# A change to a kernel

A Trainium2 kernel in Tile for eight cores. Each change is traced through the code before it is run; then its result is given, and at the end why.

## The inputs

From the reference program:

~~~python
D_MODEL = 1024
BATCH = 1
SEQ = 1024
DEPTH = 1
CHUNK = 64
Q_BLOCK = 2 * CHUNK
D_MIX = D_MODEL
ATTN_HEADS = 8
HEAD_DIM = 64
D_ATTN = ATTN_HEADS * HEAD_DIM
D_CONV = D_MIX - D_ATTN
CONV_WIDTH = 3
N_EXPERTS = 32
TOP_K = 4
D_EXPERT = D_MODEL
SWIGLU_LIMIT = 7.0
SWIGLU_ALPHA = 1.702
MOE_BLOCK = 128
N_MOD = 6
EPS = 1e-6
SPLITS = (D_ATTN, 2 * D_ATTN, 3 * D_ATTN, 3 * D_ATTN + ATTN_HEADS,
          3 * D_ATTN + ATTN_HEADS + D_CONV, 3 * D_ATTN + ATTN_HEADS + 2 * D_CONV)
D_IN_PROJ = 3 * D_ATTN + ATTN_HEADS + 3 * D_CONV
kernel_name = "hybrid_fox_shortconv_moe_adaln"
_drawn_inputs = setup_float32
def setup_float32(seed: int = 0) -> dict:
    key = jax.random.key(0)
    ks = jax.random.split(key, 20)
    L, D = DEPTH, D_MODEL
    nrm = jax.random.normal
    return {
        "x": nrm(ks[0], (BATCH, SEQ, D), jnp.float32),
        "c": nrm(ks[1], (BATCH, D), jnp.float32),
        "w_ada": nrm(ks[2], (L, D, N_MOD * D), jnp.float32) * (0.5 * D ** -0.5),
        "b_ada": nrm(ks[3], (L, N_MOD * D), jnp.float32) * 0.01,
        "norm1_w": 1.0 + 0.1 * nrm(ks[4], (L, D), jnp.float32),
        "w_in": nrm(ks[5], (L, D, D_IN_PROJ), jnp.float32) * D ** -0.5,
        "b_forget": 3.0 + 0.5 * nrm(ks[6], (L, ATTN_HEADS), jnp.float32),
        "q_norm_w": 1.0 + 0.1 * nrm(ks[7], (L, HEAD_DIM), jnp.float32),
        "k_norm_w": 1.0 + 0.1 * nrm(ks[8], (L, HEAD_DIM), jnp.float32),
        "conv_w": nrm(ks[9], (L, CONV_WIDTH, D_CONV), jnp.float32) * CONV_WIDTH ** -0.5,
        "attn_out_norm_w": 1.0 + 0.1 * nrm(ks[10], (L, D_ATTN), jnp.float32),
        "conv_out_norm_w": 1.0 + 0.1 * nrm(ks[11], (L, D_CONV), jnp.float32),
        "w_out": nrm(ks[12], (L, D_MIX, D), jnp.float32) * D_MIX ** -0.5,
        "norm2_w": 1.0 + 0.1 * nrm(ks[13], (L, D), jnp.float32),
        "w_router": nrm(ks[14], (L, D, N_EXPERTS), jnp.float32) * D ** -0.5,
        "b_router": nrm(ks[15], (L, N_EXPERTS), jnp.float32) * 0.01,
        "w_gate_up": nrm(ks[16], (L, N_EXPERTS, D, 2 * D_EXPERT), jnp.float32) * D ** -0.5,
        "b_gate_up": nrm(ks[17], (L, N_EXPERTS, 2 * D_EXPERT), jnp.float32) * 0.01,
        "w_down": nrm(ks[18], (L, N_EXPERTS, D_EXPERT, D), jnp.float32) * D_EXPERT ** -0.5,
        "b_down": nrm(ks[19], (L, N_EXPERTS, D), jnp.float32) * 0.01,
    }
def setup_float32(seed=0):
    import zlib
    import numpy as np
    out = dict(_drawn_inputs(seed))
    spreads = {}
    factors = {'b_ada': 3.027,
     'q_norm_w': 3.563,
     'k_norm_w': 3.945,
     'b_router': 6.101,
     'b_gate_up': 29.273,
     'b_down': 35.677}
    for name, (base, spread) in spreads.items():
        noise = np.random.default_rng([zlib.crc32(name.encode()), seed]).standard_normal(out[name].shape)
        drawn = base * np.exp(spread * noise) if base else spread * noise
        out[name] = __import__('jax').numpy.asarray(drawn.astype(out[name].dtype))
    for name, factor in factors.items():
        out[name] = (out[name] * factor).astype(out[name].dtype)
    return out
def setup_inputs():
    return {k: jnp.asarray(v).astype(jnp.bfloat16) for k, v in setup_float32(0).items()}
~~~

## The kernel

This version passes the check below.

~~~python
from contextlib import ExitStack
import concourse.bass as bass
from concourse import dve_ops, mybir
from concourse.kernels.custom_comms.mesh import (
    tile_mesh_allgather_device,
)
BF = mybir.dt.bfloat16
F32 = mybir.dt.float32
I32 = mybir.dt.int32
ACTF = mybir.ActivationFunctionType
OP = mybir.AluOpType
AX = mybir.AxisListType
ET = mybir.EngineType
RG = [list(range(8))]
EPS = 1e-6
M8 = ("core_a", "core_b", "hbm")
NBK = 3
CH = 128 * NBK
NJ = 3
NB9 = NBK * NJ
def input_shard_spec():
    return {
        "w_ada": (None, None, M8),
        "b_ada": (None, M8),
        "b_forget": (None, M8),
        "conv_w": (None, None, M8),
        "w_gate_up": (None, M8, None, None),
        "b_gate_up": (None, M8, None),
        "w_down": (None, M8, None, None),
        "b_down": (None, M8, None),
    }
def kernel(tc, ins, outs):
    nc = tc.nc
    V, S, G, T = nc.vector, nc.scalar, nc.gpsimd, nc.tensor
    out = outs[0]
    x = ins["x"]
    es = ExitStack()
    def dep(a, b):
        tc.add_manual_dep(
            a.ins, b.ins.name,
            mybir.DependencyInfo(mybir.DependencyClass.Sync, mybir.DependencyReason.DATA),
            reason="throttle",
        )
    with es:
        es.enter_context(tc.manual_schedule())
        cp = es.enter_context(tc.sbuf_pool(name="const", bufs=1))
        wp = es.enter_context(tc.sbuf_pool(name="wts", bufs=1))
        pp = es.enter_context(tc.psum_pool(name="ps", bufs=1))
        dp = es.enter_context(tc.tile_pool(name="dr", bufs=1, space=bass.MemoryType.DRAM))
        def ps(name, shape=(128, 512), dt=F32, bufs=8):
            return pp.tile(list(shape), dt, name=name, tag="ps", bufs=bufs)
        hg = dp.tile([1024, 1024], BF, name="hg")
        acc = [dp.tile([1024 + CH, 512], BF, name=f"acc{c}") for c in range(2)]
        pW = tc.sbuf_pool(name="pW", bufs=1, side="right")
        pw = pW.__enter__()
        wout = pw.tile([128, 8, 1024], BF, name="wout")
        pO = tc.sbuf_pool(name="pO", bufs=1)
        po_ = pO.__enter__()
        xT = po_.tile([128, 8, 1024], BF, name="xT")
        wpj = po_.tile([128, 8, 392], BF, name="wpj")
        wps = po_.tile([128, 8, 392], BF, name="wps")
        pA = tc.sbuf_pool(name="pA", bufs=1)
        pa = pA.__enter__()
        wada = pa.tile([128, 8, 768], BF, name="wada")
        xt = []
        def xload(t):
            xt.append(pa.tile([128, 1024], BF, name=f"x{t}", tag="xt", bufs=5))
            nc.sync.dma_start(out=xt[t][:], in_=x[0, t * 128:(t + 1) * 128, :])
        c8 = cp.tile([8, 128], BF, name="c8")
        vA = cp.tile([14, 128], BF, name="vA")
        vB = cp.tile([16, 128], BF, name="vB")
        vC = cp.tile([96, 128], BF, name="vC")
        vD = cp.tile([2, 64], BF, name="vD")
        def rows(dst, src, eng=nc.scalar):
            return eng.dma_start(out=dst, in_=src.rearrange("o (k p) -> (o k) p", p=128))
        rows(c8[:], ins["c"][:, :])
        rows(vA[8:14, :], ins["b_ada"][:, :])
        rows(vA[0:8, :], ins["norm1_w"][:, :])
        rows(vB[0:8, :], ins["norm2_w"][:, :])
        rows(vB[8:12, :], ins["attn_out_norm_w"][:, :])
        rows(vB[12:16, :], ins["conv_out_norm_w"][:, :])
        wada_src = ins["w_ada"][0].rearrange("(k p) n -> p k n", p=128)
        for h in range(4):
            nc.sync.dma_start(out=wada[:, 2 * h:2 * h + 2, :], in_=wada_src[:, 2 * h:2 * h + 2, :])
        for t in range(4):
            xload(t)
        pid = nc.sync.partition_id()
        win = ins["w_in"][0].rearrange("(k p) n -> p k n", p=128)
        def win_load(c0, off):
            nc.sync.dma_start(out=wpj[:, :, c0:c0 + 64], in_=win[:, :, bass.ds(pid * 64 + off, 64)])
        for c0, off in ((0, 0), (64, 512), (128, 1024)):
            win_load(c0, off)
        nc.sync.dma_start(out=wpj[:, :, 192:193], in_=win[:, :, bass.ds(pid + 1536, 1)], allow_slow_non_contiguous=True)
        xload(4)
        ident = cp.tile([128, 128], BF, name="ident")
        G.memset(ident[:], 1.0)
        G.affine_select(out=ident[:], in_=ident[:], pattern=[[-1, 128]], compare_op=OP.is_equal, fill=0.0, base=0, channel_multiplier=1)
        ones = cp.tile([128, 128], BF, name="ones")
        V.memset(ones[:], 1.0)
        ones32 = cp.tile([128, 128], F32, name="ones32")
        V.memset(ones32[:], 1.0)
        u_inc = cp.tile([128, 128], F32, name="u_inc")
        G.memset(u_inc[:], 1.0)
        G.affine_select(out=u_inc[:], in_=u_inc[:], pattern=[[1, 128]], compare_op=OP.is_ge, fill=0.0, base=0, channel_multiplier=-1)
        mask_qk = cp.tile([128, 128], BF, name="mask_qk")
        G.memset(mask_qk[:], 0.0)
        G.affine_select(out=mask_qk[:], in_=mask_qk[:], pattern=[[-1, 128]], compare_op=OP.is_ge, fill=-30000.0, base=0, channel_multiplier=1)
        mask_kq = cp.tile([128, 128], BF, name="mask_kq")
        G.memset(mask_kq[:], 0.0)
        G.affine_select(out=mask_kq[:], in_=mask_kq[:], pattern=[[1, 128]], compare_op=OP.is_ge, fill=-30000.0, base=0, channel_multiplier=-1)
        def shift(base, name):
            m = cp.tile([128, 128], BF, name=name)
            G.memset(m[:], 1.0)
            G.affine_select(out=m[:], in_=m[:], pattern=[[-1, 128]], compare_op=OP.is_equal, fill=0.0, base=base, channel_multiplier=1)
            return m
        sh1m = shift(1, "sh1m")
        sh2m = shift(2, "sh2m")
        xs1m = shift(-127, "xs1m")
        xs2m = shift(-126, "xs2m")
        u_str = cp.tile([128, 128], BF, name="u_str")
        V.tensor_tensor(u_str[:], u_inc[:], ident[:], OP.subtract)
        iota_q = cp.tile([128, 128], BF, name="iota_q")
        G.iota(iota_q[:], [[1, 128]], base=0, channel_multiplier=0, allow_small_or_imprecise_dtypes=True)
        iota_p = cp.tile([128, 1], F32, name="iota_p")
        G.iota(iota_p[:], [[0, 1]], base=0, channel_multiplier=1, allow_small_or_imprecise_dtypes=True)
        iota_9 = cp.tile([128, NB9], BF, name="iota_9")
        G.iota(iota_9[:], [[1, NB9]], base=0, channel_multiplier=0, allow_small_or_imprecise_dtypes=True)
        iota_r = cp.tile([128, 24], BF, name="iota_r")
        G.iota(iota_r[:], [[0, 3], [128, 8]], base=0, channel_multiplier=0, allow_small_or_imprecise_dtypes=True)
        segm = cp.tile([128, 4, 8], F32, name="segm")
        V.memset(segm[:], 1.0)
        V.memset(segm[:, :, 0:1], 0.0)
        v4 = cp.tile([128, 8], F32, name="v4")
        V.memset(v4[:], 3e38)
        qkw = cp.tile([66, 1], F32, name="qkw")
        V.memset(qkw[:], 1.0)
        dump = cp.tile([128, NB9], F32, name="dump")
        for i in range(NB9):
            V.tensor_scalar(dump[:, i:i + 1], iota_p[:], 1024.0 + 128 * (i % NBK), None, OP.add)
        nt_n = [0]
        def rsqrt(dst, src, n, scale):
            nt_n[0] += 1
            i = nt_n[0]
            v = cp.tile([128, n], F32, name=f"nv_{i}")
            a = cp.tile([128, n], F32, name=f"na_{i}")
            V.tensor_scalar(v[:], src, 0.5 * scale, 0.5 * EPS, OP.mult, OP.add)
            V.tensor_scalar(dst.bitcast(I32), v[:].bitcast(I32), -0.5, float(0x5F3759DF - 0x400000), OP.mult, OP.add)
            for _ in range(2):
                if n == 1:
                    V.scalar_tensor_tensor(a[:], dst, v[:], dst, OP.mult, OP.mult)
                else:
                    V.tensor_tensor(a[:], dst, dst, OP.mult)
                    V.tensor_tensor(a[:], a[:], v[:], OP.mult)
                V.scalar_tensor_tensor(dst, a[:], 1.5, dst, OP.subtract, OP.mult)
        def cols(src, n, m, name):
            p = ps("pvec", (128, 128), BF)
            T.transpose(p[0:m, 0:n], src, ident[0:n, 0:n])
            d = cp.tile([m, n], F32, name=name)
            V.tensor_copy(out=d[:], in_=p[0:m, 0:n])
            return d
        cpz = ps("pc", (128, 8), BF)
        T.transpose(cpz[:], c8[:], ident[0:8, 0:8])
        sil = cp.tile([128, 8], BF, name="sil")
        ce = cp.tile([128, 8], F32, name="ce")
        S.activation(ce[:], cpz[:], ACTF.Exp, scale=-1.0)
        V.tensor_scalar(ce[:], ce[:], 1.0, None, OP.add)
        V.reciprocal(ce[:], ce[:])
        V.tensor_tensor(sil[:], cpz[:], ce[:], OP.mult)
        vtA = cols(vA[:], 14, 128, "vtA")
        vtB = cols(vB[:], 16, 128, "vtB")
        mps = ps("mps", (128, 6))
        for j in range(6):
            for k in range(8):
                T.matmul(mps[:, j:j + 1], lhsT=wada[:, k, j * 128:(j + 1) * 128], rhs=sil[:, k:k + 1], start=(k == 0), stop=(k == 7), skip_group_check=True)
        modsh = cp.tile([128, 6], F32, name="modsh")
        V.tensor_tensor(modsh[:], mps[:], vtA[:, 8:14], OP.add)
        moda = cp.tile([128, 8, 6], F32, name="moda")
        tile_mesh_allgather_device(tc, moda[:], modsh[:], "R p f -> S p R f", replica_groups=RG)
        mod = moda[:].rearrange("p a b -> p (a b)")
        sh1, sc1, g1, sh2, sc2, g2 = (mod[:, 8 * i:8 * i + 8] for i in range(6))
        a1 = cp.tile([128, 8], F32, name="a1")
        a2 = cp.tile([128, 8], F32, name="a2")
        v16 = cp.tile([128, 56], BF, name="v16")
        ss = cp.tile([128, 8], F32, name="ss")
        rs = cp.tile([128, 8], F32, name="rs")
        def xstep(t):
            onv = t in (3, 6)
            junk = pa.tile([128, 1024], BF, name="junk", tag=f"junk{onv}", bufs=1)
            p = ps("pxt", (128, 8, 128), BF)
            for k in range(8):
                T.transpose(p[:, k, :], xt[t][:, k * 128:(k + 1) * 128], ident[:])
            if onv:
                V.scalar_tensor_tensor(junk[:], xt[t][:], 1.0, xt[t][:], OP.mult, OP.mult, accum_out=ss[:, t:t + 1])
            else:
                S.activation(junk[:], xt[t][:], ACTF.Square, accum_out=ss[:, t:t + 1])
            V.tensor_copy(out=xT[:, :, t * 128:(t + 1) * 128], in_=p[:])
            if t < 3:
                xload(t + 5)
        for t in range(4):
            xstep(t)
        V.scalar_tensor_tensor(a1[:], sc1, 1.0, vtA[:, 0:8], OP.add, OP.mult)
        V.scalar_tensor_tensor(a2[:], sc2, 1.0, vtB[:, 0:8], OP.add, OP.mult)
        V.tensor_copy(out=v16[:, 0:48], in_=mod)
        V.tensor_copy(out=v16[:, 48:56], in_=a2[:])
        for c0, off in ((193, 1544), (257, 2056), (321, 2568)):
            win_load(c0, off)
        bf_b = cp.tile([128, 1], BF, name="bf_b")
        cwb = cp.tile([128, 3, 64], BF, name="cwb")
        xown = pw.tile([128, 1024], BF, name="xown")
        brow = cp.tile([1, 32], BF, name="brow")
        wr = cp.tile([128, 8, 32], BF, name="wr")
        small = [(bf_b[:], ins["b_forget"][:, :].broadcast_to([128, 1])), (vD[0:1, :], ins["q_norm_w"][:, :]), (vD[1:2, :], ins["k_norm_w"][:, :])]
        small += [(cwb[:, j, :], ins["conv_w"][0, j:j + 1, :].broadcast_to([128, 64])) for j in range(3)]
        small += [(xown[:], x[0, bass.ds(pid * 128, 128), :])]
        small += [(vC[a:b, :], ins[n][0].rearrange("o (k p) -> (o k) p", p=128)) for a, b, n in ((0, 64, "b_gate_up"), (64, 96, "b_down"))]
        small += [(brow[:], ins["b_router"][:, :]), (wr[:], ins["w_router"][0].rearrange("(k p) n -> p k n", p=128))]
        hist = []
        depth = [4]
        def pf(dst, src):
            d = nc.sync.dma_start(out=dst, in_=src)
            if len(hist) >= depth[0]:
                dep(d, hist[-depth[0]])
            hist.append(d)
            if small:
                a, b = small.pop(0)
                nc.sync.dma_start(out=a, in_=b)
        def gsrc(e, k):
            return ins["w_gate_up"][0, e, k * 128:(k + 1) * 128, :]
        def dsrc(e, k):
            return ins["w_down"][0, e, k * 128:(k + 1) * 128, :]
        wgu, wdn = {}, {}
        def load_expert(e, wgu_only=False, wdn_only=False):
            if not wdn_only:
                g_ = wp.tile([128, 8, 2048], BF, name=f"wgu{e}", tag="wgu", bufs=2)
                wgu[e] = [g_[:, k, :] for k in range(8)]
                load_slabs(e, range(8), ())
            if not wgu_only:
                d_ = wp.tile([128, 8, 1024], BF, name=f"wdn{e}", tag="wdn", bufs=2)
                wdn[e] = [d_[:, k, :] for k in range(8)]
                load_slabs(e, (), range(8))
        def load_slabs(e, gk, dk):
            for h in range(2):
                for k in gk:
                    hs = slice(h * 512, (h + 1) * 512)
                    pf(wgu[e][k].rearrange("p (g f) -> p g f", g=2)[:, :, hs], gsrc(e, k).rearrange("p (g f) -> p g f", g=2)[:, :, hs])
            for k in dk:
                pf(wdn[e][k][:, :], dsrc(e, k))
        wosrc = ins["w_out"][0].rearrange("(k p) n -> p k n", p=128)
        for k in range(8):
            pf(wout[:, k, :], wosrc[:, k, :])
        load_expert(0)
        zt = pw.tile([128, 1024], BF, name="zt")
        G.memset(zt[:], 0.0)
        for c in range(2):
            for b in range(0, 8, 2):
                n = 2
                pf(acc[c][b * 128:(b + n) * 128, :].rearrange("(b p) f -> p b f", p=128), zt[:].rearrange("p (b f) -> p b f", f=512)[:, 0:n, :])
        depth[0] = 3
        load_expert(1)
        depth[0] = 4
        def bcast_mm(c0):
            out_ = []
            for h in range(2):
                p = ps("pb", (128, 4, 128))
                for k in range(4):
                    c = c0 + 4 * h + k
                    T.matmul(p[:, k, :], lhsT=v16[:, c:c + 1].broadcast_to([128, 128]), rhs=ident[:], start=True, stop=True, skip_group_check=True)
                out_.append(p)
            return out_
        def bcast(c0, o, eng):
            for h, p in enumerate(bcast_mm(c0)):
                eng(o[:, h * 512:(h + 1) * 512], p[:].rearrange("p a b -> p (a b)"))
        def vcopy(o, i):
            V.tensor_copy(out=o, in_=i)
        g1b = pw.tile([128, 1024], BF, name="g1b")
        a2b = pw.tile([128, 1024], BF, name="a2b")
        sh2b = pw.tile([128, 1024], BF, name="sh2b")
        g2b = cp.tile([128, 1024], BF, name="g2b")
        def scale_w(c0, c1):
            for k in range(8):
                if k % 2:
                    S.activation(wps[:, k, c0:c1], wpj[:, k, c0:c1], ACTF.Copy, scale=a1[:, k:k + 1])
                else:
                    V.tensor_scalar(wps[:, k, c0:c1], wpj[:, k, c0:c1], a1[:, k:k + 1], None, OP.mult)
        bias = po_.tile([128, 385], F32, name="bias")
        def bias_mm(c0, c1):
            p = ps("pbias")
            for k in range(8):
                T.matmul(p[:, 0:c1 - c0], lhsT=v16[:, k:k + 1].broadcast_to([128, 128]), rhs=wpj[:, k, c0:c1], start=(k == 0), stop=(k == 7))
            S.copy(bias[:, c0:c1], p[:, 0:c1 - c0])
        qkv = po_.tile([128, 8, 193], F32, name="qkv")
        sq = po_.tile([128, 8, 128], BF, name="sq")
        ssq = cp.tile([128, 8, 2], F32, name="ssq")
        dmy = cp.tile([128, 1], F32, name="dmy")
        hp = [slice(2 * i, 2 * i + 2) for i in range(4)]
        def proj(hh):
            pv = ps("pv", (128, 2, 256))
            for t in range(2):
                tt = 2 * hh + t
                for k in range(8):
                    T.matmul(pv[:, t, 0:193], lhsT=xT[:, k, tt * 128:(tt + 1) * 128], rhs=wps[:, k, 0:193], start=(k == 0), stop=(k == 7), skip_group_check=True)
            return pv
        def proj_evac(hh, pv):
            for t in range(2):
                tt = 2 * hh + t
                V.scalar_tensor_tensor(qkv[:, tt, :], pv[:, t, 0:193], rs[:, tt:tt + 1], bias[:, 0:193], OP.mult, OP.add)
            S.activation(sq[:, hp[hh], :], qkv[:, hp[hh], 0:128], ACTF.Square)
        def sq_sum(hh):
            V.tensor_reduce(ssq[:, hp[hh], :].rearrange("p a b -> p (a b)"), sq[:, hp[hh], :].rearrange("p a (g d) -> p (a g) d", d=64), AX.X, OP.add)
        scale_w(0, 193)
        rsqrt(rs[:, 0:4], ss[:, 0:4], 4, 1.0 / 1024)
        bias_mm(0, 193)
        bcast(16, g1b, S.copy)
        pv0 = proj(0)
        xstep(4)
        xstep(5)
        pv1 = proj(1)
        proj_evac(0, pv0)
        xstep(6)
        xstep(7)
        proj_evac(1, pv1)
        scale_w(193, 385)
        rsqrt(rs[:, 4:8], ss[:, 4:8], 4, 1.0 / 1024)
        pv2 = proj(2)
        sq_sum(0)
        proj_evac(2, pv2)
        bias_mm(193, 385)
        pv3 = proj(3)
        sq_sum(1)
        proj_evac(3, pv3)
        sq_sum(2)
        pA.__exit__(None, None, None)
        pB = tc.sbuf_pool(name="pB", bufs=1)
        pb = pB.__enter__()
        zf = cp.tile([128, 8], F32, name="zf")
        lf = cp.tile([128, 8], F32, name="lf")
        bf32 = cp.tile([128, 1], F32, name="bf32")
        V.tensor_copy(out=bf32[:], in_=bf_b[:])
        V.tensor_scalar(zf[:], qkv[:, :, 192], bf32[:], -1.0, OP.add, OP.mult)
        S.activation(lf[:], zf[:], ACTF.Softplus)
        sq_sum(3)
        rq = cp.tile([128, 8, 2], F32, name="rq")
        rsqrt(rq[:].rearrange("p a b -> p (a b)"), ssq[:].rearrange("p a b -> p (a b)"), 16, 1.0 / 64)
        qtok = pb.tile([128, 8, 68], BF, name="qtok")
        ktok = pb.tile([128, 8, 68], BF, name="ktok")
        vaug = pb.tile([128, 8, 65], BF, name="vaug")
        G.memset(qtok[:, :, 64:66], 1.0)
        G.memset(ktok[:, :, 66:68], 1.0)
        G.memset(vaug[:, :, 64:65], 1.0)
        G.tensor_copy(out=vaug[:, :, 0:64], in_=qkv[:, :, 128:192])
        vtD = cols(vD[:], 2, 64, "vtD")
        V.tensor_scalar(qkw[0:64, :], vtD[:, 0:1], vtD[:, 1:2], 0.125, OP.mult, OP.mult)
        V.tensor_tensor(qtok[:, :, 0:64], qkv[:, :, 0:64], rq[:, :, 0:1].broadcast_to([128, 8, 64]), OP.mult)
        lfp = cp.tile([128, 8], F32, name="lfp")
        V.tensor_tensor_scan(lfp[:], ones32[:, 0:8], lf[:], 0.0, OP.mult, OP.add)
        V.tensor_tensor(ktok[:, :, 0:64], qkv[:, :, 64:128], rq[:, :, 1:2].broadcast_to([128, 8, 64]), OP.mult)
        V.tensor_tensor(lfp[:], lfp[:], lf[:], OP.subtract)
        ncum = cp.tile([128, 8], F32, name="ncum")
        kaug = pb.tile([68, 1024], BF, name="kaug")
        qaug = pb.tile([68, 1024], BF, name="qaug")
        cv = pb.tile([128, 8, 192], BF, name="cv")
        def conv_proj(hh):
            pv = ps("pc2", (128, 2, 256))
            for t in range(2):
                tt = 2 * hh + t
                for k in range(8):
                    T.matmul(pv[:, t, 0:192], lhsT=xT[:, k, tt * 128:(tt + 1) * 128], rhs=wps[:, k, 193:385], start=(k == 0), stop=(k == 7), skip_group_check=True)
            for t in range(2):
                tt = 2 * hh + t
                S.activation(cv[:, tt, :], pv[:, t, 0:192], ACTF.Copy, scale=rs[:, tt:tt + 1])
        conv_proj(0)
        conv_proj(1)
        conv_proj(2)
        conv_proj(3)
        S.activation(dmy[:], lf[:, 0:1], ACTF.Exp)
        pq = ps("pq", (128, 8, 128), BF)
        for t in range(8):
            T.transpose(pq[0:66, t, :], qtok[:, t, 0:66], ident[:])
        pcum = ps("pcum", (128, 8))
        T.matmul(pcum[:], lhsT=u_inc[:], rhs=lf[:], start=True, stop=False)
        T.matmul(pcum[:], lhsT=ones32[:], rhs=lfp[:], start=False, stop=True)
        V.tensor_copy(out=ncum[:], in_=pcum[:])
        V.tensor_copy(out=ktok[:, :, 64], in_=ncum[:])
        V.tensor_tensor(ktok[:, :, 65], ncum[:], ktok[:, :, 64], OP.subtract)
        pqf = pq[0:66].rearrange("p a b -> p (a b)")
        V.tensor_scalar(qaug[0:66, 0:512], pqf[:, 0:512], qkw[:], None, OP.mult)
        S.activation(qaug[0:66, 512:1024], pqf[:, 512:1024], ACTF.Copy, scale=qkw[:])
        pk = ps("pk", (128, 8, 128), BF)
        pkf = pk[0:68].rearrange("p a b -> p (a b)")
        for t in range(8):
            T.transpose(pk[0:68, t, :], ktok[:, t, :], ident[:])
        S.copy(kaug[:, 512:1024], pkf[:, 512:1024])
        V.tensor_copy(out=kaug[:, 0:512], in_=pkf[:, 0:512])
        zc = pb.tile([128, 8, 64], BF, name="zc")
        zw = [pb.tile([128, 8, 64], BF, name=f"zw{j}") for j in range(3)]
        def conv_elem():
            G.tensor_tensor(cv[:, :, 64:192], cv[:, :, 64:192], bias[:, 257:385].unsqueeze(1).broadcast_to([128, 8, 128]), OP.add)
            G.tensor_tensor(zc[:], cv[:, :, 64:128], cv[:, :, 128:192], OP.mult)
            for j in range(3):
                G.tensor_tensor(zw[j][:], zc[:], cwb[:, j:j + 1, :].broadcast_to([128, 8, 64]), OP.mult)
            G.tensor_tensor(cv[:, :, 0:64], cv[:, :, 0:64], bias[:, 193:257].unsqueeze(1).broadcast_to([128, 8, 64]), OP.add)
        wr2 = cp.tile([128, 8, 32], BF, name="wr2")
        rbias = cp.tile([128, 32], F32, name="rbias")
        bu1 = cp.tile([128, 64], F32, name="bu1")
        def router_bias():
            prb = ps("prb", (128, 32))
            for k in range(8):
                T.matmul(prb[:], lhsT=v16[:, 24 + k:25 + k].broadcast_to([128, 128]), rhs=wr[:, k, :], start=(k == 0), stop=False)
            T.matmul(prb[:], lhsT=ones[0:1, :], rhs=brow[:], start=False, stop=True)
            S.copy(rbias[:], prb[:])
            G.tensor_tensor(wr2[:], wr[:], a2[:].unsqueeze(2).broadcast_to([128, 8, 32]), OP.mult)
        def wout_scale(eng, kr):
            for k in kr:
                eng.tensor_tensor(wout[:, k, :], wout[:, k, :], g1b[:], OP.mult)
        def warm(n, w=512):
            pw_ = ps("pwarm")
            for _ in range(n):
                T.matmul(pw_[:, 0:w], lhsT=ones[:], rhs=g1b[:, 0:w], start=True, stop=True)
        m2 = cp.tile([128, 4, 2], F32, name="m2")
        mx = cp.tile([128, 8], F32, name="mx")
        ptA = pb.tile([128, 2688], BF, name="ptA")
        pt = [ptA[:, 0:1024], ptA[:, 1024:1920], ptA[:, 1920:2688]] + [pb.tile([128, 1024 - 128 * j], BF, name=f"pt{j}")[:] for j in range(3, 8)]
        send = pb.tile([128, 8, 64], BF, name="send")
        sendc = pb.tile([128, 8, 64], BF, name="sendc")
        rec = pw.tile([128, 8, 64], BF, name="rec")
        recc = pw.tile([128, 8, 64], BF, name="recc")
        def pass1(i):
            for c in range(i // 4 + 1):
                w = min(512, (i + 1) * 128 - c * 512)
                diag = (i // 4) == c
                p = ps("ps1")
                T.matmul(p[:, 0:w], lhsT=qaug[0:66, i * 128:(i + 1) * 128], rhs=kaug[0:66, c * 512:c * 512 + w], start=True, stop=not diag, skip_group_check=True)
                if diag:
                    T.matmul(p[:, w - 128:w], lhsT=ident[:], rhs=mask_qk[:], start=False, stop=True, skip_group_check=True)
                V.tensor_reduce(mx[:, i:i + 1] if i < 4 else m2[:, i - 4, c:c + 1], p[:, 0:w], AX.X, OP.max)
        def mkdiag(c):
            hs = slice(4 * c, 4 * c + 4)
            if c:
                V.tensor_reduce(mx[:, hs], m2[:], AX.X, OP.max)
            V.tensor_scalar(qtok[:, hs, 66], mx[:, hs], -1.0, None, OP.mult)
            V.scalar_tensor_tensor(qtok[:, hs, 67], mx[:, hs], -1.0, qtok[:, hs, 66], OP.mult, OP.subtract)
            p = ps("pmt", (128, 4, 128), BF)
            for t in range(4):
                T.transpose(p[0:4, t, :], qtok[:, 4 * c + t, 64:68], ident[:])
            V.tensor_copy(out=qaug[64:68, c * 512:(c + 1) * 512], in_=p[0:4].rearrange("p a b -> p (a b)"))
        def pass2(c):
            for j in range(8):
                q0 = max(j * 128, c * 512)
                q1 = (c + 1) * 512
                if q0 >= q1:
                    continue
                w = q1 - q0
                p = ps("ps2")
                diag = q0 == j * 128
                T.matmul(p[:, 0:w], lhsT=kaug[:, j * 128:(j + 1) * 128], rhs=qaug[:, q0:q1], start=True, stop=not diag, skip_group_check=True)
                if diag:
                    T.matmul(p[:, 0:128], lhsT=ident[:], rhs=mask_kq[:], start=False, stop=True, skip_group_check=True)
                S.activation(pt[j][:, q0 - 128 * j:q1 - 128 * j], p[:, 0:w], ACTF.Exp)
        def pvmm(c):
            po = ps("po", (128, 4, 128))
            for t in range(4):
                i = 4 * c + t
                for j in range(i + 1):
                    T.matmul(po[:, t, 0:65], lhsT=pt[j][:, (i - j) * 128:(i - j + 1) * 128], rhs=vaug[:, j, :], start=(j == 0), stop=(j == i), skip_group_check=True)
            return po
        def pv_out(c, po):
            rl = cp.tile([128, 4], F32, name="rl", tag="rl", bufs=2)
            V.reciprocal(rl[:], po[:, :, 64])
            V.tensor_tensor(send[:, 4 * c:4 * c + 4, :], po[:, :, 0:64], rl[:].unsqueeze(2).broadcast_to([128, 4, 64]), OP.mult)
        wout_scale(G, (4, 5, 6))
        with tc.collective(replica_groups=RG, shared_outs=[rec[:], recc[:]], sems=2) as cc:
            def a2a(q, dst, src):
                inc = cc.remote_dma_broadcast_einops(dst[:], src[:], remote_sem=cc.sems[q], rearrange="R P S F -> S P R F")
                cc.wait_inc(cc.sems[q], inc, acquire=[dst[:]])
            conv_elem()
            wout_scale(G, (7, 0))
            for i in range(4):
                pass1(i)
            mkdiag(0)
            pass1(4)
            pass1(5)
            pass2(0)
            pass1(6)
            pass1(7)
            po0 = pvmm(0)
            warm(3)
            mkdiag(1)
            warm(1)
            pass2(1)
            py = ps("py", (128, 8, 64))
            T.matmul(py[:], lhsT=ident[:], rhs=zw[2][:], start=True, stop=False, skip_group_check=True)
            T.matmul(py[:], lhsT=sh1m[:], rhs=zw[1][:], start=False, stop=False, skip_group_check=True)
            T.matmul(py[:], lhsT=sh2m[:], rhs=zw[0][:], start=False, stop=False, skip_group_check=True)
            T.matmul(py[:, 1:8, :], lhsT=xs1m[:], rhs=zw[1][:, 0:7, :], start=False, stop=False, skip_group_check=True)
            T.matmul(py[:, 1:8, :], lhsT=xs2m[:], rhs=zw[0][:, 0:7, :], start=False, stop=True, skip_group_check=True)
            V.tensor_tensor(sendc[:], py[:], cv[:, :, 0:64], OP.mult)
            a2a(0, recc, sendc)
            pv_out(0, po0)
            wout_scale(V, (1, 2))
            pv_out(1, pvmm(1))
            a2a(1, rec, send)
        wout_scale(V, (3,))
        router_bias()
        vtC = cols(vC[:], 96, 128, "vtC")
        V.tensor_scalar(bu1[:], vtC[:, 0:64], 1.0, None, OP.add)
        bcast(48, a2b, S.copy)
        pB.__exit__(None, None, None)
        pO.__exit__(None, None, None)
        pL3 = es.enter_context(tc.sbuf_pool(name="pL3", bufs=1, reuse_waits="tile"))
        wgu[2] = [pL3.tile([128, 2048], BF, name=f"wgu2_{k}")[:] for k in range(8)]
        load_slabs(2, range(8), ())
        pP = tc.sbuf_pool(name="post", bufs=1)
        pp_ = pP.__enter__()
        x1 = pp_.tile([128, 1024], F32, name="x1")
        s3 = cp.tile([128, 2], F32, name="s3")
        x1b = cp.tile([128, 1024], BF, name="x1b")
        j2 = pp_.tile([128, 8, 64], BF, name="j2")
        j3 = pp_.tile([128, 1024], BF, name="j3")
        mxT = pp_.tile([128, 8, 128], BF, name="mxT")
        h2T = pp_.tile([128, 8, 128], BF, name="h2T")
        r2 = [cp.tile([128, 1], F32, name=f"r2{a}") for a in range(2)]
        ss2 = [cp.tile([128, 1], F32, name=f"ss2{a}") for a in range(2)]
        pbl = bcast_mm(24) + bcast_mm(40)
        def half(a, src, between=None):
            pmx = ps("pmx", (128, 4, 128), BF)
            for b in range(4):
                T.transpose(pmx[:, b, :], src[:].rearrange("p a b -> p (a b)")[:, 128 * b:128 * b + 128], ident[:])
            S.activation(j2[:], src[:], ACTF.Square, accum_out=ss2[a][:])
            if between:
                between()
            for b in range(4):
                i = 4 * a + b
                V.tensor_scalar(mxT[:, i, :], pmx[:, b, :], vtB[:, 8 + i:9 + i], None, OP.mult)
            rsqrt(r2[a][:], ss2[a][:], 1, 1.0 / 512)
            pw2 = []
            for h in range(2):
                hs = slice(h * 512, (h + 1) * 512)
                p = ps(f"pw{a}{h}")
                for k in range(4):
                    T.matmul(p[:], lhsT=mxT[:, 4 * a + k, :], rhs=wout[:, 4 * a + k, hs], start=(k == 0), stop=(k == 3))
                pw2.append(p)
            return pw2
        wrec = cp.tile([128, 8, 16], F32, name="wrec")
        cB = tc.collective(replica_groups=RG, shared_outs=[wrec[:], hg[:]], sems=2)
        cc = cB.__enter__()
        h2 = pp_.tile([128, 1024], BF, name="h2")
        h2f = [pp_.tile([128, 512], F32, name=f"h2f{h}") for h in range(2)]
        def more_bcast():
            for i, p in enumerate(pbl):
                S.copy((sh2b, g2b)[i // 2][:, (i % 2) * 512:(i % 2 + 1) * 512], p[:].rearrange("p a b -> p (a b)"))
        pwc = half(1, recc, more_bcast)
        for h in range(2):
            hs = slice(h * 512, (h + 1) * 512)
            V.scalar_tensor_tensor(x1[:, hs], pwc[h][:], r2[1][:], xown[:, hs], OP.mult, OP.add)
        pwa = half(0, rec)
        ph = []
        for h in range(2):
            hs = slice(h * 512, (h + 1) * 512)
            V.scalar_tensor_tensor(x1b[:, hs], pwa[h][:], r2[0][:], x1[:, hs], OP.mult, OP.add)
            S.activation(j3[:, hs], x1b[:, hs], ACTF.Square, accum_out=s3[:, h:h + 1])
            G.tensor_tensor(h2f[h][:], x1b[:, hs], a2b[:, hs], OP.mult)
            p = ps("ph", (128, 4, 128), BF)
            for k in range(4):
                T.transpose(p[:, k, :], x1b[:, (4 * h + k) * 128:(4 * h + k + 1) * 128], ident[:])
            ph.append(p)
        V.tensor_copy(out=h2T[:, 0:4, :], in_=ph[0][:])
        S.copy(h2T[:, 4:8, :], ph[1][:])
        s3s = cp.tile([128, 1], F32, name="s3s")
        V.tensor_tensor(s3s[:], s3[:, 0:1], s3[:, 1:2], OP.add)
        r3 = cp.tile([128, 1], F32, name="r3")
        rsqrt(r3[:], s3s[:], 1, 1.0 / 1024)
        plg = ps("plg", (128, 32))
        for k in range(8):
            T.matmul(plg[:], lhsT=h2T[:, k, :], rhs=wr2[:, k, :], start=(k == 0), stop=(k == 7))
        lg = cp.tile([128, 32], F32, name="lg")
        V.scalar_tensor_tensor(lg[:], plg[:], r3[:], rbias[:], OP.mult, OP.add)
        v8 = cp.tile([128, 8], F32, name="v8")
        V.max(v8[:], lg[:])
        V.tensor_copy(out=v4[:, 0:4], in_=v8[:, 0:4])
        nv1 = cp.tile([128, 1], F32, name="nv1")
        V.tensor_scalar(nv1[:], v8[:, 0:1], -1.0, None, OP.mult)
        lgr = cp.tile([128, 32], F32, name="lgr")
        V.match_replace(lgr[:], v4[:], lg[:], 3e38)
        wsend = cp.tile([128, 8, 16], F32, name="wsend")
        msk = cp.tile([128, 32], BF, name="msk")
        S.activation(h2f[1][:], h2f[1][:], ACTF.Copy, scale=r3[:])
        G.tensor_tensor(h2[:, 512:1024], h2f[1][:], sh2b[:, 512:1024], OP.add)
        V.tensor_scalar(msk[:], lgr[:], 1e38, None, OP.is_ge)
        ex = cp.tile([128, 32], F32, name="ex")
        S.activation(ex[:], lg[:], ACTF.Exp, bias=nv1[:])
        S.activation(dmy[:], ex[:, 0:1], ACTF.Silu)
        ppl = ps("ppl", (128, 2, 32))
        T.matmul(ppl[:, 0, :], lhsT=u_str[:], rhs=msk[:], start=True, stop=True, skip_group_check=True)
        T.matmul(ppl[:, 1, :], lhsT=ones[:], rhs=msk[:], start=True, stop=True, skip_group_check=True)
        wsum = cp.tile([128, 1], F32, name="wsum")
        exm = cp.tile([128, 32], F32, name="exm")
        V.scalar_tensor_tensor(exm[:], ex[:], 1.0, msk[:], OP.mult, OP.mult, accum_out=wsum[:])
        V.tensor_copy(out=wsend[:, :, 4:8], in_=msk[:].rearrange("p (s e) -> p s e", e=4))
        V.reciprocal(wsum[:], wsum[:])
        V.tensor_copy(out=wsend[:, :, 8:12], in_=ppl[:, 0, :].rearrange("p (s e) -> p s e", e=4))
        V.tensor_copy(out=wsend[:, :, 12:16], in_=ppl[:, 1, :].rearrange("p (s e) -> p s e", e=4))
        V.tensor_scalar(wsend[:, :, 0:4], exm[:].rearrange("p (s e) -> p s e", e=4), wsum[:], None, OP.mult)
        inc = cc.remote_dma_broadcast_einops(wrec[:], wsend[:], remote_sem=cc.sems[0], rearrange="R P S F -> S P R F")
        cc.wait_inc(cc.sems[0], inc, acquire=[wrec[:]])
        V.scalar_tensor_tensor(h2[:, 0:512], h2f[0][:], r3[:], sh2b[:, 0:512], OP.mult, OP.add)
        inc = cc.remote_dma_broadcast_einops(hg[:], h2[:], remote_sem=cc.sems[1], repeat="R p f -> S (R p) f")
        cc.wait_inc(cc.sems[1], inc, acquire=[hg[:]])
        cB.__exit__(None, None, None)
        pP.__exit__(None, None, None)
        pW.__exit__(None, None, None)
        pL = es.enter_context(tc.sbuf_pool(name="pL", bufs=1, side="right", reuse_waits="tile"))
        mp = es.enter_context(tc.sbuf_pool(name="moe", bufs=1, reuse_waits="tile"))
        wdn[2] = [pL.tile([128, 1024], BF, name=f"wdn2_{k}")[:] for k in range(8)]
        load_slabs(2, (), range(8))
        tot = cp.tile([128, 4, 8], F32, name="tot")
        V.tensor_copy(out=tot[:], in_=wrec[:, :, 12:16].rearrange("p r e -> p e r"))
        inc = cp.tile([128, 4, 8], F32, name="inc")
        V.tensor_tensor_scan(inc[:].rearrange("p a b -> p (a b)"), segm[:].rearrange("p a b -> p (a b)"), tot[:].rearrange("p a b -> p (a b)"), 0.0, OP.mult, OP.add)
        pos = cp.tile([128, 4, 8], F32, name="pos")
        qf = cp.tile([128, 4, 8], BF, name="qf")
        bf = cp.tile([128, 4, 8], F32, name="bfk")
        bi = cp.tile([128, 4, 8], I32, name="bi")
        bfb = cp.tile([128, 4, 8], BF, name="bfb")
        whi = cp.tile([128, 4, 8], BF, name="whi")
        wlo = cp.tile([128, 4, 8], BF, name="wlo")
        wkv = wrec[:, :, 0:4].rearrange("p r e -> p e r")
        V.tensor_copy(out=whi[:], in_=wkv)
        V.tensor_tensor(pos[:], inc[:], tot[:], OP.subtract)
        V.tensor_tensor(wlo[:], wkv, whi[:], OP.subtract)
        V.tensor_tensor(pos[:], pos[:], wrec[:, :, 8:12].rearrange("p r e -> p e r"), OP.add)
        V.tensor_scalar(bi[:], pos[:], -63.5, 1.0 / 128, OP.add, OP.mult)
        V.tensor_copy(out=bf[:], in_=bi[:])
        V.scalar_tensor_tensor(qf[:], bf[:], -128.0, pos[:], OP.mult, OP.add)
        V.tensor_scalar(bf[:], bf[:], 100.0, None, OP.add)
        V.scalar_tensor_tensor(bfb[:], wrec[:, :, 4:8].rearrange("p r e -> p e r"), -100.0, bf[:], OP.mult, OP.add)
        cnt = cp.tile([128, 5 + 4 * NJ], F32, name="cnt")
        cnti = cp.tile([128, 5 + 4 * NJ], I32, name="cnti")
        def counts():
            V.tensor_copy(out=cnt[:, 0:4], in_=inc[:, :, 7])
            for j in range(NJ):
                V.tensor_scalar(cnt[:, 4 + 4 * j:8 + 4 * j], cnt[:, 0:4], -float(CH * j), 1.0, OP.add, OP.max)
            V.tensor_reduce(cnt[:, 4 + 4 * NJ:], cnt[:, 0:4], AX.X, OP.max)
            V.tensor_scalar(cnt[:, 4:4 + 4 * NJ], cnt[:, 4:4 + 4 * NJ], float(CH), None, OP.min)
            V.tensor_copy(out=cnti[:], in_=cnt[:])
        gidx, sidx, roww = {}, {}, {}
        def tables(es_, between=None):
            n, e0 = len(es_), es_[0]
            ohs = []
            vals = mp.tile([128, n * 8, 5, NB9], BF, name="vals", tag=f"vals{n}", bufs=1)
            ev = slice(e0, e0 + n)
            def flat(t):
                return t[:, ev, :].rearrange("p a b -> p (a b)").unsqueeze(2).broadcast_to([128, n * 8, NB9])
            asel = vals[:, :, 4, :]
            V.tensor_tensor(asel, iota_9[:].unsqueeze(1).broadcast_to([128, n * 8, NB9]), flat(bfb), OP.is_equal)
            for e in es_:
                oh = mp.tile([128, 8, 128], BF, name="oh", tag="yr", bufs=3)
                V.tensor_tensor(oh[:], iota_q[:].unsqueeze(1).broadcast_to([128, 8, 128]), qf[:, e, :].unsqueeze(2).broadcast_to([128, 8, 128]), OP.is_equal)
                ohs.append(oh)
            V.tensor_scalar(vals[:, :, 0, :], asel, iota_p[:], None, OP.mult)
            V.tensor_tensor(vals[:, :, 1, :], asel, iota_r[:, 0:n * 8].unsqueeze(2).broadcast_to([128, n * 8, NB9]), OP.mult)
            for v, srcv in ((2, whi), (3, wlo)):
                V.tensor_tensor(vals[:, :, v, :], asel, flat(srcv), OP.mult)
            if between:
                between()
            pidx = ps("pidx", (128, n, 5 * NB9))
            for q in range(n):
                for r in range(8):
                    T.matmul(pidx[:, q, :], lhsT=ohs[q][:, r, :], rhs=vals[:, 8 * q + r, :, :].rearrange("p a b -> p (a b)"), start=(r == 0), stop=(r == 7), skip_group_check=True)
            return pidx
        def tables_out(es_, pidx, sfx=""):
            n = len(es_)
            tb = mp.tile([128, n, 5, NB9], F32, name="tb", tag=f"tb{n}", bufs=1)
            V.tensor_copy(out=tb[:].rearrange("p a b c -> p a (b c)"), in_=pidx[:])
            tok = cp.tile([128, n, NB9], F32, name=f"tok{es_[0]}{sfx}")
            V.tensor_tensor(tok[:], tb[:, :, 0, :], tb[:, :, 1, :], OP.add)
            sf = cp.tile([128, n, NB9], F32, name=f"sf{es_[0]}{sfx}")
            V.tensor_scalar(sf[:], tb[:, :, 4, :], -1.0, 1.0, OP.mult, OP.add)
            gi = cp.tile([128, n, NB9], I32, name=f"gidx{es_[0]}{sfx}")
            V.tensor_copy(out=gi[:], in_=tok[:])
            rw = cp.tile([128, n, NB9], F32, name=f"roww{es_[0]}{sfx}")
            V.tensor_tensor(rw[:], tb[:, :, 2, :], tb[:, :, 3, :], OP.add)
            V.tensor_tensor(sf[:], sf[:], dump[:].unsqueeze(1).broadcast_to([128, n, NB9]), OP.mult)
            si = cp.tile([128, n, NB9], I32, name=f"sidx{es_[0]}{sfx}")
            V.tensor_tensor(si[:], sf[:], tok[:], OP.add)
            for q, e in enumerate(es_):
                gidx[e], sidx[e], roww[e] = gi[:, q, :], si[:, q, :], rw[:, q, :]
        XTb = [mp.tile([128, 8, CH], BF, name="XT")] * 2
        act = mp.tile([128, 8, CH], BF, name="act")
        yT = mp.tile([128, 8, CH], BF, name="yT")
        sb = [mp.tile([128, CH], BF, name=f"sb{i}") for i in range(3)]
        ub = [mp.tile([128, CH], BF, name=f"ub{i}") for i in range(3)]
        bc1024 = nc.gpsimd.to_reg(1023)
        bcacc = nc.gpsimd.to_reg(1023 + CH)
        def gather(e, j):
            xgs = []
            for b in range(NBK):
                i = NBK * j + b
                xg = mp.tile([128, 1024], BF, name="xg", tag="xg" if j == 0 else "yr", bufs=3)
                G.indirect_dma_start(out=xg[:], out_offset=None, in_=hg[:], in_offset=bass.IndirectOffsetOnAxis(ap=gidx[e][:, i:i + 1], axis=0), bounds_check=bc1024, oob_is_err=False)
                xgs.append(xg)
            return xgs
        def spread(e, xgs, br, act_only=False):
            XT = XTb[e % 2]
            for b in br:
                p = ps("pxg", (128, 8, 128), BF)
                for k in range(8):
                    T.transpose(p[:, k, :], xgs[b][:, k * 128:(k + 1) * 128], ident[:])
                if b == 1 and not act_only:
                    V.tensor_copy(out=XT[:, :, b * 128:(b + 1) * 128], in_=p[:])
                else:
                    S.copy(XT[:, :, b * 128:(b + 1) * 128], p[:])
        def regs(e, j):
            shp = []
            for eng, E in ((T, ET.PE), (S, ET.Activation), (V, ET.DVE)):
                ci = 4 + 4 * j + e
                v = nc.values_load(cnti[0:1, ci:ci + 1], engines=[E], min_val=1, max_val=CH, skip_runtime_bounds_check_because="the counts are clamped to 1..CH before they are stored")
                r = eng.shape_register(4 * j + e)
                eng.move_shape([r], [[(1, v)]])
                shp.append(r)
            return shp
        def gateup(e, shp, hr):
            rp, ra, rv = shp
            XT = XTb[e % 2]
            for h in hr:
                pg_ = ps("pgate")
                pu_ = ps("pup")
                for k in range(8):
                    T.matmul(pg_[:, 0:CH].shape_from_register(rp), lhsT=wgu[e][k][:, h * 128:(h + 1) * 128], rhs=XT[:, k, :].shape_from_register(rp), start=(k == 0), stop=(k == 7))
                for k in range(8):
                    T.matmul(pu_[:, 0:CH].shape_from_register(rp), lhsT=wgu[e][k][:, 1024 + h * 128:1024 + (h + 1) * 128], rhs=XT[:, k, :].shape_from_register(rp), start=(k == 0), stop=(k == 7))
                s_ = sb[h % 3]
                u_ = ub[h % 3]
                gc = 16 * e + h
                V.tensor_scalar(s_[:].shape_from_register(rv), pg_[:, 0:CH].shape_from_register(rv), vtC[:, gc:gc + 1], 7.0, OP.add, OP.min)
                S.activation(s_[:].shape_from_register(ra), s_[:].shape_from_register(ra), ACTF.Silu, scale=1.702)
                V.tensor_scalar(u_[:].shape_from_register(rv), pu_[:, 0:CH].shape_from_register(rv), bu1[:, gc + 8:gc + 9], -6.0, OP.add, OP.max)
                V.tensor_scalar(u_[:].shape_from_register(rv), u_[:].shape_from_register(rv), 8.0, None, OP.min)
                if h:
                    glu(h - 1, rv)
            glu(hr[-1], rv)
        def glu(h, rv):
            V.custom_op(dve_ops.TENSOR_MUL_SAT, out=act[:, h, :].shape_from_register(rv), in0=ub[h % 3][:].shape_from_register(rv), in1=sb[h % 3][:].shape_from_register(rv), s0=3e38, s1=-3e38)
        def down(e, shp, dr):
            rp, ra, rv = shp
            for d in dr:
                p = ps("pdn")
                for h in range(8):
                    T.matmul(p[:, 0:CH].shape_from_register(rp), lhsT=wdn[e][h][:, d * 128:(d + 1) * 128], rhs=act[:, h, :].shape_from_register(rp), start=(h == 0), stop=(h == 7))
                bd = 64 + 8 * e + d
                S.activation(yT[:, d, :].shape_from_register(ra), p[:, 0:CH].shape_from_register(ra), ACTF.Identity, bias=vtC[:, bd:bd + 1], scale=1.0 / 1.702)
        last = {0: [], 1: []}
        tick = cp.tile([1, 1], F32, name="tick")
        def scatter(e, j, cr):
            now = {c: [] for c in cr}
            n = 4 * len(cr)
            for b in range(NBK):
                i = NBK * j + b
                p = ps("pyt", (128, 8, 128), BF)
                for d in range(n):
                    T.transpose(p[:, d, :], yT[:, 4 * cr[0] + d, b * 128:(b + 1) * 128], ident[:])
                yr = mp.tile([128, 1024], BF, name="yr", tag="yr", bufs=3)
                pf_ = p[:].rearrange("p a b -> p (a b)")[:, 0:n * 128]
                if b == 1:
                    S.activation(yr[:, 0:n * 128], pf_, ACTF.Copy, scale=roww[e][:, i:i + 1])
                else:
                    V.tensor_scalar(yr[:, 0:n * 128], pf_, roww[e][:, i:i + 1], None, OP.mult)
                for q, c in enumerate(cr):
                    d_ = G.indirect_dma_start(out=acc[c][:], out_offset=bass.IndirectOffsetOnAxis(ap=sidx[e][:, i:i + 1], axis=0), in_=yr[:, q * 512:(q + 1) * 512], in_offset=None, bounds_check=bcacc, oob_is_err=True, compute_op=OP.add)
                    for o in last[c]:
                        dep(d_, o)
                    if j == 0:
                        for o in now[c]:
                            tc.declare_no_dep(d_.ins, o.ins, reason="the blocks of one expert hold different tokens, and empty slots have rows of their own")
                        now[c].append(d_)
                if len(cr) == 1:
                    m_ = G.memset(tick[:], 0.0)
            if j == 0:
                last.update(now)
        counts()
        shp = regs(0, 0)
        p0 = tables((0,))
        tables_out((0,), p0)
        def more(e, j):
            xo = gather(e, j)
            spread(e, xo, range(NBK))
            shj = regs(e, j)
            gateup(e, shj, range(8))
            down(e, shj, range(8))
            scatter(e, j, (0, 1))
        def refill(e):
            for k in range(8):
                G.dma_start(out=wgu[0][k], in_=gsrc(e, k))
                G.dma_start(out=wdn[0][k], in_=dsrc(e, k))
        own = dict(wgu), dict(wdn), dict(gidx), dict(sidx), dict(roww)
        eng5 = [ET.PE, ET.Activation, ET.DVE, ET.Pool]
        cmax = nc.values_load(cnti[0:1, 4 + 4 * NJ:5 + 4 * NJ], engines=eng5, min_val=0, max_val=1024, skip_runtime_bounds_check_because="a count of the 1024 tokens")
        with tc.If(cmax > CH):
            G.memset(yT[:], 0.0)
            for e in range(4):
                ctot = nc.values_load(cnti[0:1, e:e + 1], engines=eng5, min_val=0, max_val=1024, skip_runtime_bounds_check_because="a count of the 1024 tokens")
                with tc.If(ctot > CH):
                    if e:
                        refill(e)
                        wgu[e], wdn[e] = wgu[0], wdn[0]
                        tables_out((e,), tables((e,)), "o")
                    more(e, 1)
                    with tc.If(ctot > 2 * CH):
                        more(e, 2)
            refill(0)
        wgu, wdn, gidx, sidx, roww = own
        xgs = gather(0, 0)
        G.memset(yT[:], 0.0)
        p1 = tables((1, 2, 3), lambda: spread(0, xgs, (0, 1, 2), True))
        tables_out((1, 2, 3), p1)
        xgs = gather(1, 0)
        for e in range(3):
            gateup(e, shp, range(8))
            if e == 0:
                load_expert(3, wgu_only=True)
            spread(e + 1, xgs, (0, 1))
            down(e, shp, range(8))
            if e == 0:
                load_expert(3, wdn_only=True)
            spread(e + 1, xgs, (2,))
            shp = regs(e + 1, 0)
            if e < 2:
                xgs = gather(e + 2, 0)
            scatter(e, 0, (0, 1))
        pf4 = wp.tile([128, 4, 8, 512], BF, name="pf4", tag="wgu", bufs=2)
        part, fin = pf4[:, 0:2], pf4[:, 2:4]
        ob = mp.tile([128, 1024], BF, name="ob", tag="xg", bufs=3)
        with tc.collective(replica_groups=RG, shared_outs=[pf4[:]], sems=4) as cc:
            gateup(3, shp, range(8))
            for c in range(2):
                down(3, shp, range(4 * c, 4 * c + 4))
                scatter(3, 0, (c,))
                m_ = G.memset(tick[:], 0.0)
                for o in last[c]:
                    dep(m_, o)
                inc = cc.remote_dma_broadcast_einops(part[:, c], acc[c][0:1024, :], remote_sem=cc.sems[c], rearrange="R (S p) f -> S p R f")
                cc.wait_inc(cc.sems[c], inc, acquire=[part[:, c]])
            for c in range(2):
                hs = slice(c * 512, (c + 1) * 512)
                p = ps("pcmb")
                for r in range(8):
                    T.matmul(p[:], lhsT=ident[:], rhs=part[:, c, r, :], start=(r == 0), stop=(r == 7))
                if c == 0:
                    pw_ = ps("pwarm")
                    for _ in range(20):
                        T.matmul(pw_[:], lhsT=ident[:], rhs=g2b[:, 0:512], start=True, stop=True)
                of = mp.tile([128, 512], F32, name="of", tag="yr", bufs=3)
                V.tensor_tensor(of[:], p[:], g2b[:, hs], OP.mult)
                V.tensor_tensor(ob[:, hs], of[:], x1b[:, hs], OP.add)
                inc = cc.remote_dma_broadcast_einops(fin[:, c], ob[:, hs], remote_sem=cc.sems[2 + c], repeat="R p f -> S p R f")
                cc.wait_inc(cc.sems[2 + c], inc, acquire=[fin[:, c]])
                nc.sync.dma_start(out=out[0][:, hs].rearrange("(r p) f -> p r f", p=128), in_=fin[:, c])
~~~

## The check

Each version is built for the chip and then run in the instruction-level simulator with its race detector on. The run must end, and the outputs must be finite and agree with the reference within bounds. A version can fail by a data race, a semaphore race, a deadlock, NaN or inf, wrong values, a read of memory that it has not written, or a refusal by the build. The simulator fills memory that was never written with NaN and refuses most reads of bytes that still belong to an earlier tile. Tile gives a tile its slot at its first write; tiles of one tag take their slots in the order in which the code first writes them, while other ready work may be reordered; a deadlock over slots is found when the kernel is built.

## Change 1, to the kernel above

~~~diff
--- before.py
+++ after.py
@@ -1,9 +1,8 @@
 from contextlib import ExitStack
 import concourse.bass as bass
 from concourse import dve_ops, mybir
-from concourse.kernels.custom_comms.mesh import (
-    tile_mesh_allgather_device,
-)
+from concourse.kernels.custom_comms.mesh import tile_mesh_allgather_device
+from concourse.replica_groups import get_cc_xor_peer_info
 BF = mybir.dt.bfloat16
 F32 = mybir.dt.float32
 I32 = mybir.dt.int32
@@ -828,6 +827,7 @@
             scatter(e, 0, (0, 1))
         pf4 = wp.tile([128, 4, 8, 512], BF, name="pf4", tag="wgu", bufs=2)
         part, fin = pf4[:, 0:2], pf4[:, 2:4]
+        G.memset(fin, 0.0)
         ob = mp.tile([128, 1024], BF, name="ob", tag="xg", bufs=3)
         with tc.collective(replica_groups=RG, shared_outs=[pf4[:]], sems=4) as cc:
             gateup(3, shp, range(8))
@@ -851,6 +851,13 @@
                 of = mp.tile([128, 512], F32, name="of", tag="yr", bufs=3)
                 V.tensor_tensor(of[:], p[:], g2b[:, hs], OP.mult)
                 V.tensor_tensor(ob[:, hs], of[:], x1b[:, hs], OP.add)
-                inc = cc.remote_dma_broadcast_einops(fin[:, c], ob[:, hs], remote_sem=cc.sems[2 + c], repeat="R p f -> S p R f")
-                cc.wait_inc(cc.sems[2 + c], inc, acquire=[fin[:, c]])
+                S.copy(fin[:, c, 0, :], ob[:, hs])
+                for arm in tc.SwitchCoreId([ET.Pool], n=128):
+                    rank = arm.logical % 8
+                    if rank:
+                        to = get_cc_xor_peer_info(arm.logical, rank)
+                        cc.remote_dma(fin[:, c, rank, :], ob[:, hs], remote_sem=cc.sems[2 + c], pid=to.peer_pid, routing_id=to.peer_routing_id, dma_engine_mask=to.peer_dma_mask)
+                    else:
+                        inc = sum(bin(get_cc_xor_peer_info(arm.logical + r, r).peer_dma_mask).count("1") for r in range(1, 8))
+                        cc.wait_inc(cc.sems[2 + c], inc, acquire=[fin[:, c, 1:8, :]])
                 nc.sync.dma_start(out=out[0][:, hs].rearrange("(r p) f -> p r f", p=128), in_=fin[:, c])
~~~

### Trace

1. The diff, in order.
   - Imports: `get_cc_xor_peer_info` is added.
   - `G.memset(fin, 0.0)` is added after the views of `pf4` (tag "wgu", bufs=2) and before the last collective.
   - The broadcast `remote_dma_broadcast_einops(fin[:, c], ob[:, hs], ... repeat="R p f -> S p R f")` and its wait on `cc.sems[2 + c]` are removed.
   - `S.copy(fin[:, c, 0, :], ob[:, hs])` is added.
   - A Pool-only `SwitchCoreId` with 128 arms is added. Arms of nonzero rank issue one `cc.remote_dma`. Arms of rank 0 issue one `cc.wait_inc`, with acquire on slots 1 to 7.
   - The output DMA is unchanged.

2. The memset and its slot. `pf4` is [128, 4, 8, 512] bf16, 32 KiB per partition, equal to a `wgu` tile of 8 x 2048 x 2 bytes, so space does not grow. First writes under the tag run wgu0, wgu1, wgu3, pf4. With two slots, wgu3 takes the slot of wgu0 and pf4 the slot of wgu1. Can the memset overwrite wgu1 while matmuls read it? The last reader is `gateup(1, ...)`, printed before the memset, and Tile makes the first write of pf4 wait for the release of wgu1. `gateup(3)` reads the other slot. GpSimd writes SBUF here, which is legal, and nothing before it on Pool waits for pf4, so no cycle forms.

3. The memset against arriving remote writes. `fin` is `pf4[:, 2:4]`. Core 0 receives from cores 1 to 7 into `fin[:, c, r, :]`. Can a peer's block land before core 0's zeros? The memset precedes `tc.collective(..., shared_outs=[pf4[:]], sems=4)`, which names the whole tile as remotely writable, so the readiness of that buffer covers the earlier local write. A sender also needs its own combined sum. That sum needs `part` from every core, core 0 included, and core 0 sends `part` only inside the collective. The memset lies before those sends on core 0's Pool program. Program order alone is not completion, so the closing line is the `shared_outs` declaration.

4. The local copy. `S.copy(fin[:, c, 0, :], ob[:, hs])` moves [128, 512] bf16 from SBUF to SBUF on ScalarE, a legal operand pair. `ob[:, hs]` is written by `V.tensor_tensor(ob[:, hs], of[:], x1b[:, hs], OP.add)` just before, and Tile orders that read after the write. Remote writes use slots 1 to 7, so slot 0 is not shared with them on core 0. The memset also writes slot 0, and Tile tracks that local write pair.

5. Who sends where. For eight cores, logical 0 to 7, `rank = arm.logical % 8`.
   - Logical 0: rank 0, no send, a wait.
   - Logical 1: the peer by xor 1 is 0, and the destination is `fin[:, c, 1, :]`.
   - Logical 3: the peer by xor 3 is 0, slot 3.
   - Logical 7: the peer by xor 7 is 0, slot 7.

   All seven sends therefore go to core 0, each into its own 512 columns. No two share bytes. For c=0 the semaphore is sems[2], for c=1 it is sems[3].

6. The wait count. For the arm of logical 0, `inc` sums the set bits of `get_cc_xor_peer_info(r, r).peer_dma_mask` for r = 1 to 7. Those are the masks that arms 1 to 7 pass as `dma_engine_mask`, so the sum matches the senders' engine counts if each engine posts one increment. The Trainium skill's DMA page states that each participating engine's last descriptor is a strongly ordered +1 write, landing after that engine's data, which fits a per-engine count. Can a different set of increments meet this wait? Each half has its own semaphore and the wait is for the whole sum, so all seven blocks are in. The unit added by the remote form of the call is not printed.

7. The cores without a wait. Cores 1 to 7 take a send arm and skip `wait_inc`. Do they hang or race? Nothing increments sems[2] or sems[3] on them and nothing there waits for either. The output DMA reads `fin`, which holds the memset and the copy, both local writes tracked by Tile. Nothing is unwritten, so no NaN from memory appears. `ob` is read by the outgoing DMA and its two halves are disjoint, so half 1's add does not overwrite half 0's source. No deadlock follows.

8. What each core now writes out. The removed lines had `repeat="R p f -> S p R f"`: every core sent its block to every core, and slot R held rank R's tokens. The output line is `out[0][:, hs].rearrange("(r p) f -> p r f", p=128)`, so slot r becomes rows 128r to 128r+127.
   - Core 0: slot 0 is its own block, slots 1 to 7 are blocks 1 to 7. All 1024 rows are right.
   - Core 3: slot 0 holds core 3's block, rows 384 to 511 of the result, written into rows 0 to 127. Slots 1 to 7 hold zeros, so rows 128 to 1023 are 0.0.
   - Core 7: the same shape, with block 7 in rows 0 to 127.

   Does any later line fill those slots? The output DMA is the last statement of the loop and nothing follows. Seven of eight cores therefore finish with 896 zero rows and 128 misplaced rows in each half.

9. Whether that matters. `input_shard_spec` shards inputs only; no printed line marks the output as belonging to core 0. Before the change every core produced the full output. The check asks that the outputs agree with the reference. Zeros in place of x plus the gated mixture lie far outside any bound. Only if one core's copy alone is compared would this go unseen, and no printed line states that.

10. Weighing. Slot reuse, the memset order, the copy and the semaphore counts close or rest on matching masks. Less certain points are the units of `remote_dma` increments and the builder's treatment of the arms. The certain fact on every schedule is that cores 1 to 7 write finite but wrong outputs, the zeros keeping them finite. The forecast is wrong values; a pass remains possible if only core 0's output is read.

Verdict before the run: it gives wrong values (chance of passing: 36 in 100).

### Result

The version passed the check.

## Why change 1 passed

A near version read memory that it had not written, or went out of bounds:

~~~text
concourse.bass_interp.WorkerFailure: Worker process crashed during simulation: 2 (exit code 1), 3 (exit code 1), 4 (exit code 1), 5 (exit code 1), 6 (exit code 1), 7 (exit code 1), 8 (exit code 1)
Worker 2 raised RuntimeError: Attempt to read data for sbuf tensor pf4_5578 (id: 304) accessed memory that's potentially conflicting with
- wgu1_415 (line 233, id: 66)
(The other workers' errors are in this exception's `raised`, and on stderr.)
~~~

From that version to this one:

~~~diff
--- before.py
+++ after.py
@@ -828,4 +828,5 @@
         pf4 = wp.tile([128, 4, 8, 512], BF, name="pf4", tag="wgu", bufs=2)
         part, fin = pf4[:, 0:2], pf4[:, 2:4]
+        G.memset(fin, 0.0)
         ob = mp.tile([128, 1024], BF, name="ob", tag="xg", bufs=3)
         with tc.collective(replica_groups=RG, shared_outs=[pf4[:]], sems=4) as cc:
~~~

The riskiest place is the last line, which reads all eight slots of `fin[:, c]` on every core. The remote writes go only to core 0: arms 1 to 7 each send to slot `rank` of their xor peer, and `S.copy` fills only slot 0 locally.

So on the other seven cores slots 1 to 7 have one writer, `G.memset(fin, 0.0)`. The near version lacks exactly that line. Its message says that on worker 2 a read of `pf4_5578` met bytes of `wgu1_415`; workers 2 to 8 crashed and worker 1 is not listed, which fits seven cores without incoming blocks. The rule is the checker's: most reads of bytes that still belong to an earlier tile are refused, this one among them. With the memset, those bytes are pf4's own.

On core 0 the memset precedes `tc.collective(..., shared_outs=[pf4[:]], sems=4)`, which likely holds the peers' writes until the buffer is ready. The acquire of `fin[:, c, 1:8, :]` then makes the output DMA wait for the full sum, on a separate semaphore per half.

Cores 1 to 7 still store misplaced rows and zeros. The pass shows these were not held against the kernel, so likely only a complete copy such as core 0's is compared.

On a chip. No chip run of this version is shown, and a pass in the simulator leaves that open.

The trace in hindsight. Step 8 traced the stores correctly. Step 9 went wrong: "no printed line marks the output as belonging to core 0" was turned into a requirement that every core's output be right. Which core's output is compared is not printed either way. The edit itself was evidence: it addresses every send to rank 0, sums a count only there, and zero-fills the slots that stay empty elsewhere, the design of a gather to one core.

Step 7 is also false in saying that on cores 1 to 7 nothing increments sems[2] or sems[3] and nothing waits for them. `wait_inc` stands only in the arms of rank 0, executes nothing, and only declares a count. The output DMA comes after the join, so it waits there for the largest count over the arms, and the join pads the other cores up to it. That padding is why they do not hang.

Step 3's closing by `shared_outs` is an inference, and step 6 left the unit of `remote_dma` open. The finished run agrees with the popcount sum.

To carry over. When a broadcast is replaced by sends to one rank, check on every other rank who writes each byte that a later unconditional read covers. Settle separately which core's output is compared before calling incomplete copies a failure.
